# Hybrid S5 and RWKV block with gated merge and squared-ReLU feed-forward

A Trainium2 kernel in Tile, and a series of changes to it. Each change is traced through the code, then its result is given.

The kernel runs four phases over 2048 rows: `phase_a` normalises the input, projects it and is handed the S5 buffers, `phase_b` runs the RWKV recurrence and the gate projections, `phase_c` applies the GLU, merges the branches and adds the residual, and `phase_d` computes the feed-forward and the final norm. Operands of the dense projections are split into a high and a low F32R part, and `mm3` accumulates three products of them in one PSUM bank. Intermediate results pass between phases through DRAM tiles such as `h_d` and `x1_d`. Python generators, `weave`, `robin` and the `Late` queue fix the written order, and under `tc.manual_schedule()` each engine follows that order. Slots of tagged tiles and generated semaphores order the engines against each other.

## The inputs

The reference program's inputs, by name, type and shape:

~~~text
x: float32 [1, 2048, 1024]
norm1_g: float32 [1, 1024]
w_in: float32 [1, 1024, 4352]
lam_re: float32 [1, 32, 64]
lam_im: float32 [1, 32, 64]
log_dt: float32 [1, 32]
b_re: float32 [1, 32, 64, 16]
b_im: float32 [1, 32, 64, 16]
c_re: float32 [1, 32, 16, 64]
c_im: float32 [1, 32, 16, 64]
d_skip: float32 [1, 512]
w_glu: float32 [1, 512, 512]
b_glu: float32 [1, 512]
mu_rwkv: float32 [1, 1792]
w0: float32 [1, 512]
w2: float32 [1, 64, 512]
a0: float32 [1, 512]
a2: float32 [1, 64, 512]
g2: float32 [1, 128, 512]
k_k: float32 [1, 512]
k_a: float32 [1, 512]
r_k: float32 [1, 8, 64]
lnx_g: float32 [1, 512]
lnx_b: float32 [1, 512]
w_branch: float32 [1, 1024, 1024]
w_out: float32 [1, 1024, 1024]
norm2_g: float32 [1, 1024]
w_ff1: float32 [1, 1024, 4096]
w_ff2: float32 [1, 4096, 1024]
norm_f_g: float32 [1024]
~~~

## The kernel

This version passes the check below. Parts that the changes do not touch are left out, as marked.

~~~python
import math
from contextlib import ExitStack
import numpy as np
import concourse.bass as bass
import concourse.tile as tile
from concourse import mybir
from concourse._compat import with_exitstack
F32 = mybir.dt.float32
F32R = mybir.dt.float32r
U32 = mybir.dt.uint32
I32 = mybir.dt.int32
ACTF = mybir.ActivationFunctionType
ALU = mybir.AluOpType
PSUM = bass.MemoryType.PSUM
DRAM = bass.MemoryType.DRAM
S = 2048
DM = 1024
NK = DM // 128
WT = 512
NW = S // WT
KAPPA = math.exp(-0.5)
VEC = ["norm1_g", "mu_rwkv", "norm2_g", "b_glu", "w0", "a0", "k_k", "k_a", "r_k", "lnx_g", "lnx_b"]
VEC_N = {"norm1_g": 8, "mu_rwkv": 14, "norm2_g": 8}
VOFF = {}
# ... lines 25 to 28 left out
NVEC = _o
CST = [("ident", 128), ("r7", 16), ("bo", 128), ("bo64", 128), ("cent", 128), ("msi", 128),
       ("lvl", 320), ("i64", 64), ("rst", 512)]
COFF = {}
# ... lines 33 to 36 left out
NCST = _o
NCST_A = 144
def shape_constants():
    c = np.zeros((128, NCST), np.float32)
    def put(n, a):
        o, w = COFF[n]
        c[:, o:o + w] = a
# ... lines 44 to 58 left out
    put("rst", np.tile((np.arange(128) % 64 != 0).astype(np.float32), 4)[None, :])
    return np.concatenate([c, lv[0].astype(np.float32)], 1)
NCST_T = NCST + 64
def weave(main, *others, ratio=1):
    others = [g for g in others if g is not None]
    for _ in main:
        for _ in range(ratio):
            for g in list(others):
                if next(g, StopIteration) is StopIteration:
                    others.remove(g)
    for g in others:
        for _ in g:
            pass
def robin(*gens):
    gens = [g for g in gens if g is not None]
    live = [g for g in gens if not getattr(g, "side", False)]
    while live:
        for g in list(gens):
            if next(g, StopIteration) is StopIteration:
                gens.remove(g)
                if g in live:
                    live.remove(g)
class Side:
    side = True
    def __init__(self, g):
        self.g = g
    def __next__(self):
        return next(self.g)
    def __iter__(self):
        return self
class Late:
    def __init__(self, n=1):
        self.q, self.n = [], n
    def put(self, f):
        self.q.append(f)
        while len(self.q) > self.n:
            self.q.pop(0)()
    def flush(self):
        while self.q:
            self.q.pop(0)()
def mm3(nc, ps, wh, wl, xh, xl, start, stop):
    nc.tensor.matmul(ps, wh, xl, start=start, stop=False)
    nc.tensor.matmul(ps, wl, xh, start=False, stop=False)
    nc.tensor.matmul(ps, wh, xh, start=False, stop=stop)
class Net:
    pass
def split_const(x, n):
    parts = []
    for i in range(n):
        if i < n - 1:
            m, e = math.frexp(x)
            p = math.ldexp(round(m * 512), e - 9)
        else:
            p = x
        parts.append(p)
        x -= p
    return parts
def rms_scale(nc, pool, K, xt, name, sq):
    ss = pool.tile([128, 1], F32, tag="ss", name=f"ss{name}")
    nc.scalar.activation(sq, xt, ACTF.Square, accum_out=ss)
    rs = pool.tile([128, 1], F32, tag="rs", name=f"rs{name}")
    nc.gpsimd.tensor_scalar(rs, ss, 1.0 / DM, 1e-6, op0=ALU.mult, op1=ALU.add)
    rq = pool.tile([128, 1], F32, tag="rq", name=f"rq{name}")
    nc.gpsimd.tensor_tensor(rq, rs, K.mhalf, op=ALU.pow)
    return rq
def s5_stream(tc, nc, K, io, u_d, z_d, pool, ps):
    NP = 2
    st = pool.tile([128, 32], F32, name="lam")
    nc.sync.dma_start(st, io["lam"])
    ldt = pool.tile([128, 16], F32, name="ldt")
    for e in range(2):
        nc.sync.dma_start(ldt[64 * e:64 * e + 64, :], io["ldt"][e:e + 1, :].partition_broadcast(64))
    bc = pool.tile([128, 4, 16, 16], F32, name="bc")
    nc.sync.dma_start(bc, io["bc"])
    dsk = pool.tile([128, 512], F32, name="dsk")
    nc.sync.dma_start(dsk, io["dsk"].partition_broadcast(128))
    yield
    def t16(n):
        return pool.tile([128, 16], F32, name=n)
    V = nc.vector
# ... lines 139 to 141 left out
    MAGIC = 12582912.0
    en, er, ep, ex = t16("en"), t16("er"), t16("ep"), t16("ex")
    ei = [pool.tile([128, 16], I32, name=f"ei{i}") for i in range(2)]
# ... lines 145 to 185 left out
    PW = pool.tile([128, 2, 9, 16], F32, name="PW")
    PR = pool.tile([128, 2, 9, 16], F32, name="PR")
    A8 = pool.tile([128, 2, 16, 16], F32, name="A8")
    NI = pool.tile([128, 2, 16, 16], F32, name="NI")
# ... lines 190 to 194 left out
    def cmul(orr, oi, ar, ai, br, bi):
        V.tensor_tensor(c1, ai, bi, op=ALU.mult)
        V.tensor_tensor(c2, ai, br, op=ALU.mult)
        V.tensor_tensor(orr, ar, br, op=ALU.mult)
        V.tensor_tensor(oi, ar, bi, op=ALU.mult)
        V.tensor_tensor(orr, orr, c1, op=ALU.subtract)
        V.tensor_tensor(oi, oi, c2, op=ALU.add)
# ... lines 202 to 226 left out
    bb = pool.tile([128, 2, 16, 16], F32, name="bb")
    t256 = pool.tile([128, 16, 16], F32, tag="tg", name="t256")
# ... lines 229 to 236 left out
    CB = pool.tile([128, 2, NP, 2, 16], F32, name="CB")
    FB = pool.tile([128, 2, NP, 2, 8, 16], F32, name="FB")
    X = pool.tile([128, 2, NP, 257], F32, name="X")
    TZ = pool.tile([128, 8, 2 * NP, 16], F32, name="TZ")
# ... lines 241 to 245 left out
    def s5ps(n):
        return ps.tile([128, 512], F32, tag="s5", name=n)
    def prev_x(c0):
        return X[:, :, :, c0:c0 + 128]
    for q in range(16 // NP):
# ... lines 251 to 253 left out
        ut = pool.tile([128, 2, 8, fw], F32, tag="ut", name=f"ut{q}")
        for hf in range(2):
            nc.sync.dma_start(ut[:, hf], u_d.rearrange("(h c t) f -> h c t f", h=2, t=8)[hf, :, :, f0:f0 + fw])
        G = pool.tile([128, 2, NP, 8, 16], F32, tag="G", name=f"G{q}")
        tg = pool.tile([128, NP, 8, 16], F32, tag="tg", name=f"tg{q}")
        shp = [128, NP, 8, 16]
        def pw(a, i, lo):
            return a[:, i, lo:lo + 8, p0:p0 + NP].rearrange("p t g -> p g t").unsqueeze(3).to_broadcast(shp)
        def mb(a, i):
            return a[:, i, p0:p0 + NP, :].unsqueeze(2).to_broadcast(shp)
# ... lines 264 to 273 left out
        F0 = pool.tile([128, 2, NP, 8, 16], F32, tag="F0", name=f"F0{q}")
# ... lines 275 to 292 left out
        E = pool.tile([128, 2, NP, 128], F32, tag="E", name=f"E{q}")
# ... lines 294 to 299 left out
        KK = pool.tile([128, 2 * NP, 16], F32, tag="KK", name=f"KK{q}")
# ... lines 301 to 306 left out
        ug = pool.tile([128, 2, 2 * NP, 8, 16], F32, tag="ug", name=f"ug{q}")
# ... lines 308 to 310 left out
        uT = pool.tile([128, 2 * NP, 256], F32, tag="uT", name=f"uT{q}")
# ... lines 312 to 328 left out
        XB = X[:, :, :, 1:257].rearrange("p r g (b i) -> p r g b i", i=16)
        m1 = pool.tile([128, 2, NP, 16], F32, tag="m1", name=f"m1{q}")
        m2 = pool.tile([128, 2, NP, 16], F32, tag="m2", name=f"m2{q}")
        def cof(a, ri, k, n):
            return a[:, ri, k, p0:p0 + NP].unsqueeze(2).to_broadcast([128, NP, n])
        def caxpy(dst, src, k, n, d1, d2):
            for ri in range(2):
                V.tensor_tensor(d1[:, ri, :, 0:n], src[ri], cof(A8, 0, k, n), op=ALU.mult)
                V.tensor_tensor(d2[:, ri, :, 0:n], src[1 - ri], cof(NI, ri, k, n), op=ALU.mult)
            V.tensor_tensor(d1[:, :, :, 0:n], d1[:, :, :, 0:n], d2[:, :, :, 0:n], op=ALU.add)
            V.tensor_tensor(dst, dst, d1[:, :, :, 0:n], op=ALU.add)
# ... lines 340 to 347 left out
        f1 = pool.tile([128, 15, 15], F32, tag="f1", name=f"f1{q}")
        f2 = pool.tile([128, 15, 15], F32, tag="f2", name=f"f2{q}")
        for g in range(NP):
            for ri in range(2):
                def pwb(a, r):
                    return a[:, r, 0:15, p0 + g].unsqueeze(1).to_broadcast([128, 15, 15])
                def car(r):
                    return XB[:, r, g, 0:15, 15:16].to_broadcast([128, 15, 15])
# ... lines 356 to 361 left out
        zt = pool.tile([128, 2, 8, fw], F32, tag="ut", name=f"zt{q}")
# ... lines 363 to 378 left out
def phase_a(tc, nc, K, io, u_d, pm_d, h_d, z_d):
    with ExitStack() as st:
        hpool = st.enter_context(tc.tile_pool(name="a_h", bufs=1))
        psm = st.enter_context(tc.tile_pool(name="a_psm", bufs=4, space=PSUM))
        pss = st.enter_context(tc.tile_pool(name="a_pss", bufs=4, space=PSUM))
        HH = [hpool.tile([128, NK, S // 2], F32R, name=f"hh{i}") for i in range(2)]
        HL = [hpool.tile([128, NK, S // 2], F32R, name=f"hl{i}") for i in range(2)]
        g1 = K.vec("norm1_g")
        with ExitStack() as s2:
            np_ = s2.enter_context(tc.tile_pool(name="a_n", bufs=2))
            wuh = np_.tile([128, 4, NK, 128], F32R, name="wuh", bufs=1)
            wul = np_.tile([128, 4, NK, 128], F32R, name="wul", bufs=1)
            def norm_window(w):
                xn = []
                for i in range(4):
                    t = 4 * w + i
                    xt = np_.tile([128, DM], F32, tag="xt", name=f"xt{t}")
                    nc.sync.dma_start(xt, io["x"][128 * t:128 * t + 128, :])
                    xs = np_.tile([128, DM], F32, tag="xn", name=f"xn{t}", bufs=5)
# ... lines 398 to 402 left out
                for k in range(NK):
                    pt = pss.tile([128, 512], F32, tag="s5", name=f"pt{w}_{k}")
# ... lines 405 to 414 left out
            def do_spill():
                while spill:
                    w = spill.pop(0)
                    o = 512 * (w % 2)
                    nc.sync.dma_start(h_d[0, w], HH[w // 2][:, :, o:o + 512].bitcast(F32))
                    nc.sync.dma_start(h_d[1, w], HL[w // 2][:, :, o:o + 512].bitcast(F32))
            def u_half(h):
                late = Late()
                for t in range(8):
                    pu = psm.tile([128, 512], F32, tag="mm", name=f"u{h}_{t}")
                    for k in range(NK):
                        lh = HH[h][:, k, :].rearrange("p (c t) -> p c t", t=8)[:, :, t]
                        ll = HL[h][:, k, :].rearrange("p (c t) -> p c t", t=8)[:, :, t]
                        rh, rl = wuh[:, :, k, :], wul[:, :, k, :]
                        nc.tensor.matmul(pu, lh, rl, start=(k == 0), stop=False)
                        nc.tensor.matmul(pu, ll, rh, start=False, stop=False)
                        nc.tensor.matmul(pu, lh, rh, start=False, stop=(k == NK - 1))
                        if k == 3:
                            yield
                    us = np_.tile([128, 512], F32, tag="us", name=f"us{h}_{t}")
                    nc.scalar.copy(us, pu)
                    late.put(lambda t=t, us=us: nc.sync.dma_start(
                        u_d.rearrange("(h c t) f -> h c t f", h=2, t=8)[h, :, t, :], us))
                    yield
                late.flush()
            def wu_load():
                for m in range(4):
                    wr = np_.tile([128, NK, 128], F32, tag="wur", name=f"wur{m}")
                    nc.sync.dma_start(wr, io["win"][m])
                    nc.vector.tensor_copy(wuh[:, m], wr)
                    nc.gpsimd.tensor_tensor(wul[:, m], wr, wuh[:, m], op=ALU.subtract)
                    yield
            weave(norm_window(0))
            weave(norm_window(1), wu_load())
            def rest():
                yield from norm_window(2)
                yield from norm_window(3)
            weave(u_half(0), rest())
            do_spill()
            weave(u_half(1))
        wp = st.enter_context(tc.tile_pool(name="a_w", bufs=2))
        sp = st.enter_context(tc.tile_pool(name="a_s5", bufs=1))
        mu = K.vec("mu_rwkv")
        om = wp.tile([128, 14], F32, name="om", bufs=1)
        nc.vector.tensor_scalar(om, mu, -1.0, 1.0, op0=ALU.mult, op1=ALU.add)
        def load(m):
            wr = wp.tile([128, NK, 128], F32, tag="wr", name=f"wr{m}")
            nc.sync.dma_start(wr, io["win"][m])
            wh = wp.tile([128, NK, 128], F32R, tag="wh", name=f"wh{m}")
            wl = wp.tile([128, NK, 128], F32R, tag="wl", name=f"wl{m}")
            nc.scalar.copy(wh, wr)
            nc.gpsimd.tensor_tensor(wl, wr, wh, op=ALU.subtract)
            return wh, wl
        def dense():
            nxt = load(4)
            late = Late()
            for m in range(4, 18):
                wh, wl = nxt
# ... lines 473 to 476 left out
                for w in range(NW):
                    pp = psm.tile([128, 512], F32, tag="mm", name=f"p{m}_{w}")
# ... lines 479 to 484 left out
                    sg = wp.tile([128, 512], F32, tag="sg", name=f"sg{m}_{w}", bufs=3)
# ... lines 486 to 491 left out
                    if w < NW - 1:
                        last = wp.tile([128, 1], F32, tag="lc", name=f"lc{m}_{w}")
# ... lines 494 to 499 left out
def phase_b(tc, nc, K, io, pm_d, ob_d, h_d, gt_d):
    V, A, P, T = nc.vector, nc.scalar, nc.gpsimd, nc.tensor
    NS = S // 128
    with ExitStack() as st:
        cp = st.enter_context(tc.tile_pool(name="b_c", bufs=1))
        ep = st.enter_context(tc.tile_pool(name="b_e", bufs=1))
        xp = st.enter_context(tc.tile_pool(name="b_x", bufs=3))
        ip = st.enter_context(tc.tile_pool(name="b_i", bufs=1))
        gw = st.enter_context(tc.tile_pool(name="b_w", bufs=1))
        psd = st.enter_context(tc.tile_pool(name="b_pd", bufs=2, space=PSUM))
        psg = st.enter_context(tc.tile_pool(name="b_pg", bufs=2, space=PSUM))
        psi = st.enter_context(tc.tile_pool(name="b_pi", bufs=2, space=PSUM))
        psc = st.enter_context(tc.tile_pool(name="b_pc", bufs=1, space=PSUM))
        psy = st.enter_context(tc.tile_pool(name="b_py", bufs=1, space=PSUM))
        ct = cp.tile([128, NCST_T], F32, name="cstb")
        nc.sync.dma_start(ct, io["cst"])
        def cst(n):
            o, w = COFF[n]
            return ct[:, o:o + w]
# ... lines 519 to 525 left out
        lora = cp.tile([128, 512], F32, name="lora")
        nc.sync.dma_start(lora, io["lora"])
        g2 = cp.tile([128, 512], F32, name="g2")
# ... lines 529 to 531 left out
        ika = cp.tile([128, 4], F32, name="ika")
        V.tensor_scalar(ika, k_a, -1.0, 1.0, op0=ALU.mult, op1=ALU.add)
        geps = cp.tile([128, 1], F32, name="geps")
        P.memset(geps, 64e-5)
        cmid = cp.tile([128, 4, 2 * NS + 1], F32, name="cmid")
        eend = cp.tile([128, 4, 2 * NS + 1], F32, name="eend")
        gam = cp.tile([128, 4, 2 * NS + 1], F32, name="gam")
        P.memset(eend, 0.0)
        SB = [cp.tile([128, 4, 128], F32, name=f"SB{i}") for i in range(2)]
        for t in SB:
            P.memset(t, 0.0)
        def gps(n):
            return psg.tile([128, 512], F32, tag="g", name=n)
        D = [dict() for _ in range(NS)]
        def load(s):
            d = D[s]
            for i, n in enumerate(("rm", "km", "vm")):
                d[n] = xp.tile([128, 4, 128], F32, tag=n, name=f"{n}{s}", bufs=3 if n == "vm" else 2)
                nc.sync.dma_start(d[n], pm_d[512 * i:512 * i + 512, 128 * s:128 * s + 128].rearrange(
                    "(h p) t -> p h t", p=128))
            d["xl"] = ep.tile([128, 2, 128], F32, tag="xl", name=f"xl{s}", bufs=2)
            nc.sync.dma_start(d["xl"], pm_d[1536:1792, 128 * s:128 * s + 128].rearrange("(h p) t -> p h t", p=128))
        def fl(a):
            return a.rearrange("p h t -> p (h t)")
        def elem(s):
# ... lines 557 to 562 left out
            def tmp(n):
                return ep.tile([128, 4, 128], F32, tag=n, name=f"{n}{s}")
            A.activation(xl[0:64, 1, :], xl[0:64, 1, :], ACTF.Tanh)
            sg = xp.tile([128, 128], F32, tag="sgx", name=f"sgx{s}", bufs=3)
# ... lines 567 to 575 left out
            sig, aa = tmp("sig"), xp.tile([128, 4, 128], F32, tag="aa", name=f"aa{s}", bufs=2)
# ... lines 577 to 605 left out
            for h in range(4):
                kf = ep.tile([128, 128], F32, tag=f"kf{h}", name=f"kf{s}_{h}")
# ... lines 608 to 612 left out
            AR = xp.tile([128, 4, 2, 128], F32, tag="AR", name=f"AR{s}")
# ... lines 614 to 635 left out
            kt = xp.tile([128, 4, 128], F32, tag="kt", name=f"kt{s}", bufs=2)
            V.tensor_tensor(fl(kt), fl(km), fl(e3), op=ALU.mult)
            d["kt"] = kt
            bv = xp.tile([128, 4, 128], F32, tag="bv", name=f"bv{s}", bufs=3)
# ... lines 640 to 642 left out
        def inv(s):
            d = D[s]
            AR, bt, kt, vm = d["AR"], d["bt"], d["kt"], d["vm"]
            VU = ip.tile([128, 2, 512], F32, tag="VU", name=f"VU{s}", bufs=2)
            KB = ip.tile([128, 2, 512], F32, tag="KB", name=f"KB{s}", bufs=2)
            TM = [ip.tile([128, 4, 2, 2, 64], F32, tag=f"TM{c}", name=f"TM{c}_{s}", bufs=2) for c in range(2)]
# ... lines 649 to 662 left out
            Y = ip.tile([128, 8, 64], F32, tag="Y", name=f"Y{s}", bufs=2)
            X = ip.tile([128, 8, 64], F32, tag="X", name=f"X{s}", bufs=1)
# ... lines 665 to 697 left out
            MV = ip.tile([128, 512], F32, tag="MV", name=f"MV{s}", bufs=2)
# ... lines 699 to 702 left out
        def levels(s, bs):
            d = D[s]
            TM, X, Y = d["TM"], d["X"], d["Y"]
            for b in bs:
                pp = psi.tile([128, 512], F32, tag="i", name=f"P{s}_{b}")
# ... lines 708 to 712 left out
                Ps = ip.tile([128, 8, 64], F32, tag="Ps", name=f"Ps{s}_{b}", bufs=2)
                A.copy(Ps.rearrange("p h t -> p (h t)"), pp)
                yield
                dp = psi.tile([128, 512], F32, tag="i", name=f"D{s}_{b}")
# ... lines 717 to 725 left out
        def chain(s):
            d = D[s]
            AR, VU, KB, TM, Y, MV = d["AR"], d["VU"], d["KB"], d["TM"], d["Y"], d["MV"]
            yp = psy.tile([128, 512], F32, tag="y", name=f"y{s}")
            for c in range(2):
# ... lines 731 to 733 left out
                rp = psc.tile([128, 512], F32, tag="c", name=f"R{n}")
                for h in range(4):
                    T.matmul(rp[tc_, 128 * h:128 * h + 128], AR[:, h, 0, tc_], S0[:, h, :], start=True, stop=True)
                R = ip.tile([128, 512], F32, tag="R", name=f"Rs{n}", bufs=2)
                V.tensor_tensor(R[tc_, :], rp[tc_, :], MV[tc_, :], op=ALU.add)
                yield
                up = psc.tile([128, 512], F32, tag="c", name=f"U{n}")
# ... lines 741 to 745 left out
                if n < 2 * NS - 1:
                    sp = psc.tile([128, 512], F32, tag="c", name=f"S{n}")
# ... lines 748 to 767 left out
            ys = ip.tile([128, 512], F32, tag="ys", name=f"ys{s}", bufs=2)
            A.copy(ys, yp)
            y2 = ip.tile([128, 512], F32, tag="y2", name=f"y2{s}")
# ... lines 771 to 794 left out
        def gates():
            late = Late()
            def loadw(m):
                wr = gw.tile([128, NK, 128], F32, tag="wr", name=f"gwr{m}")
                nc.sync.dma_start(wr, io["win"][18 + m % 16])
                wh = gw.tile([128, NK, 128], F32R, tag="wh", name=f"gwh{m}", bufs=2)
                wl = gw.tile([128, NK, 128], F32R, tag="wl", name=f"gwl{m}", bufs=2)
                A.copy(wh, wr)
                P.tensor_tensor(wl, wr, wh, op=ALU.subtract)
                return wh, wl
            nxt = None
            for w in range(NW):
                hs = []
                for k in range(NK):
                    r = []
                    for i in range(2):
                        t = gw.tile([128, 512], F32R, tag=f"h{i}{k}", name=f"gh{w}_{i}{k}")
# ... lines 812 to 818 left out
                for m in range(16):
# ... lines 820 to 823 left out
                    pp = psd.tile([128, 512], F32, tag="d", name=f"gp{j}")
# ... lines 825 to 828 left out
                    sg = gw.tile([128, 512], F32, tag="sg", name=f"gs{j}", bufs=2)
                    A.copy(sg, pp)
                    late.put(lambda m=m, w=w, sg=sg: nc.sync.dma_start(
                        gt_d[128 * m:128 * m + 128, 512 * w:512 * w + 512], sg))
                    yield
            late.flush()
        gg = Side(gates())
        for i in range(NS + 2):
            robin(elem(i) if i < NS else None, gg,
                  chain(i - 2) if i >= 2 else None,
                  inv(i - 1) if 0 <= i - 1 < NS else None)
        for _ in gg:
            pass
def phase_c(tc, nc, K, io, z_d, oa_d, ob_d, gt_d, x1_d):
    V, A, P, T = nc.vector, nc.scalar, nc.gpsimd, nc.tensor
    with ExitStack() as st:
        psm = st.enter_context(tc.tile_pool(name="c_m", bufs=8, space=PSUM))
        wp = st.enter_context(tc.tile_pool(name="c_w", bufs=1))
        wbh = wp.tile([128, 8, NK, 128], F32R, name="wbh")
        wbl = wp.tile([128, 8, NK, 128], F32R, name="wbl")
        def bank(n):
            return psm.tile([128, 512], F32, tag="m", name=n)
        def load_wbr():
            for f in range(8):
                wr = wp.tile([128, NK, 128], F32, tag="wr", name=f"wbr{f}", bufs=2)
                nc.sync.dma_start(wr, io["wbr"][f])
                A.copy(wbh[:, f], wr)
                P.tensor_tensor(wbl[:, f], wr, wbh[:, f], op=ALU.subtract)
                yield
        op = st.enter_context(tc.tile_pool(name="c_o", bufs=1))
        def loado(w):
            r = []
            ts = slice(512 * w, 512 * w + 512)
            for i, src in enumerate((oa_d, ob_d)):
                t = op.tile([128, 4, 512], F32, tag="or", name=f"or{w}_{i}", bufs=2)
                nc.sync.dma_start(t, src[:, ts].rearrange("(k p) t -> p k t", p=128))
                r.append(t)
            return r
        def splito(w, r):
            oh = op.tile([128, 8, 512], F32R, tag="oh", name=f"oh{w}")
            ol = op.tile([128, 8, 512], F32R, tag="ol", name=f"ol{w}")
            cur[:] = [oh, ol]
            for k in range(8):
                A.copy(oh[:, k], r[k // 4][:, k % 4])
                V.tensor_tensor(ol[:, k], r[k // 4][:, k % 4], oh[:, k], op=ALU.subtract)
                yield
        cur = []
        with ExitStack() as s2:
            gp = s2.enter_context(tc.tile_pool(name="c_g", bufs=2))
            wgh = gp.tile([128, 4, 512], F32R, name="wgh", bufs=1)
            wgl = gp.tile([128, 4, 512], F32R, name="wgl", bufs=1)
            bg = K.vec("b_glu")
            def loadz(w):
                zs = []
                for i in range(4):
                    zt = gp.tile([128, 512], F32, tag="zt", name=f"zt{w}_{i}", bufs=8)
                    nc.sync.dma_start(zt, z_d[512 * w + 128 * i:512 * w + 128 * i + 128, :])
                    zs.append(zt)
                return zs
            def tr(w, zs):
                z32 = gp.tile([128, 4, 512], F32, tag="z32", name=f"z32{w}")
                zh = gp.tile([128, 4, 512], F32R, tag="zh", name=f"zh{w}")
                zl = gp.tile([128, 4, 512], F32R, tag="zl", name=f"zl{w}")
                for k in range(4):
                    pt = bank(f"zt{w}_{k}")
                    for i in range(4):
                        T.transpose(pt[:, 128 * i:128 * i + 128], zs[i][:, 128 * k:128 * k + 128], K.ident)
                    A.copy(zh[:, k], pt)
                    V.tensor_copy(z32[:, k], pt)
                    P.tensor_tensor(zl[:, k], z32[:, k], zh[:, k], op=ALU.subtract)
                return z32, zh, zl
            late = Late()
            def glu():
                zs = loadz(0)
                wr = [wp.tile([128, NK, 128], F32, tag="wr", name=f"wgr{k}", bufs=2) for k in range(2)]
                for k in range(2):
                    wr[k] = wr[k].rearrange("p a b -> p (a b)").rearrange("p (k n) -> p k n", k=2)
                    nc.sync.dma_start(wr[k], io["wglu"][:, 2 * k:2 * k + 2])
                nz = loadz(1)
                zc = tr(0, zs)
                for k in range(4):
                    A.copy(wgh[:, k], wr[k // 2][:, k % 2])
                    V.tensor_tensor(wgl[:, k], wr[k // 2][:, k % 2], wgh[:, k], op=ALU.subtract)
                yield
                for w in range(NW):
                    z32, zh, zl = zc
                    for m in range(4):
                        pp = bank(f"g{w}_{m}")
                        for k in range(4):
                            ws = slice(128 * m, 128 * m + 128)
                            mm3(nc, pp, wgh[:, k, ws], wgl[:, k, ws], zh[:, k], zl[:, k], k == 0, k == 3)
                        sg = gp.tile([128, 512], F32, tag="sg", name=f"sg{w}_{m}", bufs=3)
                        A.activation(sg, pp, ACTF.Sigmoid, bias=bg[:, m:m + 1])
                        V.tensor_tensor(sg, sg, z32[:, m], op=ALU.mult)
                        late.put(lambda w=w, m=m, sg=sg: nc.sync.dma_start(
                            oa_d[128 * m:128 * m + 128, 512 * w:512 * w + 512], sg))
                        if m == 1 and w + 1 < NW:
                            zc = tr(w + 1, nz)
                            if w + 2 < NW:
                                nz = loadz(w + 2)
                        if w == NW - 1:
                            if m == 0:
                                sp = splito(0, loado(0))
                            for _ in range(2):
                                next(sp)
                        yield
            weave(glu(), load_wbr())
            late.flush()
        xp = st.enter_context(tc.tile_pool(name="c_x", bufs=2))
        def loadg(f, w):
            ts = slice(512 * w, 512 * w + 512)
            r = []
            for i in range(2):
                t = xp.tile([128, 512], F32, tag=f"g{i}", name=f"g{i}_{w}_{f}", bufs=2)
                nc.sync.dma_start(t, gt_d[1024 * i + 128 * f:1024 * i + 128 * f + 128, ts])
                r.append(t)
            return r
        def loadw(n, k):
            wr = xp.tile([128, 512], F32, tag="wor", name=f"wor{n}_{k}", bufs=2)
            nc.sync.dma_start(wr, io["wout"][n % 2, k])
            wh = xp.tile([128, 512], F32R, tag="woh", name=f"woh{n}_{k}", bufs=3)
            wl = xp.tile([128, 512], F32R, tag="wol", name=f"wol{n}_{k}", bufs=3)
            A.copy(wh, wr)
            P.tensor_tensor(wl, wr, wh, op=ALU.subtract)
            return wh, wl
        late = Late(4)
        gts = loadg(0, 0)
        for w in range(NW):
# ... lines 957 to 959 left out
            mh = [xp.tile([128, 512], F32R, tag=f"mh{f}", name=f"mh{w}_{f}", bufs=1) for f in range(8)]
            ml = [xp.tile([128, 512], F32R, tag=f"ml{f}", name=f"ml{w}_{f}", bufs=1) for f in range(8)]
# ... lines 962 to 981 left out
            for n in range(2):
                po = [bank(f"o{w}_{n}_{i}") for i in range(4)]
                xs = []
                for k in range(8):
                    wh, wl = wq.pop(0)
                    j = 8 * n + k + 2
                    if j < 16:
                        wq.append(loadw(j // 8, j % 8))
                    next(sp, None)
                    if k == 4:
                        late.flush()
                    if k >= 4:
                        i = k - 4
                        t0 = 512 * w + 128 * i
                        xt = xp.tile([128, 512], F32, tag="xt", name=f"xt{w}_{n}_{i}", bufs=4)
                        nc.sync.dma_start(xt, io["x"][t0:t0 + 128, 512 * n:512 * n + 512])
                        xs.append(xt)
                    for i in range(4):
                        mm3(nc, po[i], mh[k][:, 128 * i:128 * i + 128], ml[k][:, 128 * i:128 * i + 128], wh, wl,
                            k == 0, k == 7)
                for i in range(4):
                    t0 = 512 * w + 128 * i
                    V.tensor_tensor(xs[i], xs[i], po[i], op=ALU.add)
                    jk = xp.tile([128, 512], F32, tag="jk", name=f"cj{w}_{n}_{i}", bufs=1)
                    A.activation(jk, xs[i], ACTF.Square, accum_out=K.ss[:, n, 4 * w + i:4 * w + i + 1])
                    late.put(lambda t0=t0, n=n, xt=xs[i]: nc.sync.dma_start(
                        x1_d[t0:t0 + 128, 512 * n:512 * n + 512], xt))
            rw = K.rq[:, 4 * w:4 * w + 4]
            P.tensor_tensor(rw, K.ss[:, 0, 4 * w:4 * w + 4], K.ss[:, 1, 4 * w:4 * w + 4], op=ALU.add)
            P.tensor_scalar(rw, rw, 1.0 / DM, 1e-6, op0=ALU.mult, op1=ALU.add)
            P.tensor_tensor(rw, rw, K.mhalf.to_broadcast([128, 4]), op=ALU.pow)
        late.flush()
def phase_d(tc, nc, K, io, x1_d, out):
    V, A, P, T = nc.vector, nc.scalar, nc.gpsimd, nc.tensor
    HS = S // 2
    NT = HS // 128
    FB = 2
    NF = 32
    with ExitStack() as st:
        ps1 = st.enter_context(tc.tile_pool(name="d_1", bufs=4, space=PSUM))
        ps2 = st.enter_context(tc.tile_pool(name="d_2", bufs=4, space=PSUM))
        hp = st.enter_context(tc.tile_pool(name="d_h", bufs=1))
        wp = st.enter_context(tc.tile_pool(name="d_w", bufs=2))
        xp = st.enter_context(tc.tile_pool(name="d_x", bufs=2))
        g2 = K.vec("norm2_g")
        nfg = hp.tile([128, DM], F32, name="nfg")
        nc.sync.dma_start(nfg, io["nfg"].partition_broadcast(128))
        def load1(m):
            wr = wp.tile([128, NK, 128], F32, tag="w1r", name=f"w1r{m}", bufs=1)
            nc.sync.dma_start(wr, io["w1"][m % NF])
            wh = wp.tile([128, NK, 128], F32R, tag="w1h", name=f"w1h{m}")
            wl = wp.tile([128, NK, 128], F32R, tag="w1l", name=f"w1l{m}")
            A.copy(wh, wr)
            P.tensor_tensor(wl, wr, wh, op=ALU.subtract)
            return wh, wl
        def load2(m, eng=V):
            wr = wp.tile([128, DM], F32, tag="w2r", name=f"w2r{m}", bufs=1)
            nc.sync.dma_start(wr, io["w2"][m % NF])
            wh = wp.tile([128, DM], F32R, tag="w2h", name=f"w2h{m}", bufs=3)
            wl = wp.tile([128, DM], F32R, tag="w2l", name=f"w2l{m}", bufs=3)
            A.copy(wh, wr)
            eng.tensor_tensor(wl, wr, wh, op=ALU.subtract)
            return wh, wl
        def norm(half, hh, hl):
            for wi in range(2):
                hh.append(hp.tile([128, NK, 512], F32R, tag=f"hh{wi}", name=f"hh{half}_{wi}"))
                hl.append(hp.tile([128, NK, 512], F32R, tag=f"hl{wi}", name=f"hl{half}_{wi}"))
                xn = []
                for i in range(4):
                    t = 4 * wi + i
                    r0 = half * HS + 128 * t
                    xs = xp.tile([128, DM], F32, tag="xn", name=f"dxn{half}_{t}", bufs=4)
                    nc.sync.dma_start(xs, x1_d[r0:r0 + 128, :])
                    xn.append(xs)
                yield
                for i in range(4):
                    rq = K.rq[:, 8 * half + 4 * wi + i:8 * half + 4 * wi + i + 1]
                    if half == 0 and i % 2:
                        V.tensor_scalar(xn[i], xn[i], rq, None, op0=ALU.mult)
                    else:
                        A.activation(xn[i], xn[i], ACTF.Copy, scale=rq)
                    if i % 2:
                        yield
                for k in range(NK):
                    pt = ps2.tile([128, 512], F32, tag="2", name=f"dpt{half}_{wi}_{k}")
                    for i in range(4):
                        T.transpose(pt[:, 128 * i:128 * i + 128], xn[i][:, 128 * k:128 * k + 128], K.ident)
                    A.activation(hh[wi][:, k], pt, ACTF.Copy, scale=g2[:, k:k + 1])
                    V.scalar_tensor_tensor(hl[wi][:, k], pt, g2[:, k:k + 1], hh[wi][:, k], op0=ALU.mult,
                                           op1=ALU.subtract)
                    if k % 2:
                        yield
        late = Late(1)
        nxt = [load1(0)]
        def half_block(half, hh, hl, nrm, tail):
            def mid(m):
                return (hp.tile([128, HS], F32R, tag=f"mh{m % (2 * FB)}", name=f"mh{half}_{m}"),
                        hp.tile([128, HS], F32R, tag=f"ml{m % (2 * FB)}", name=f"ml{half}_{m}"))
            def more(m):
                gm = half * NF + m + 1
                if gm < 2 * NF:
                    nxt.append(load1(gm))
            def ff1(m, wi, w1, md):
                wh, wl = w1
                pp = ps1.tile([128, 512], F32, tag="1", name=f"f{half}_{m}_{wi}")
                for k in range(NK):
                    mm3(nc, pp, wh[:, k], wl[:, k], hh[wi][:, k], hl[wi][:, k], k == 0, k == NK - 1)
                r = xp.tile([128, 512], F32, tag="r", name=f"r{half}_{m}_{wi}")
                A.activation(r, pp, ACTF.Relu)
                ws = slice(512 * wi, 512 * wi + 512)
                P.tensor_tensor(r, r, r, op=ALU.mult)
                A.copy(md[0][:, ws], r)
                V.tensor_tensor(md[1][:, ws], r, md[0][:, ws], op=ALU.subtract)
            def fin(t):
                jk = xp.tile([128, DM], F32, tag="jk", name=f"fj{half}_{t}", bufs=1)
                rq = rms_scale(nc, xp, K, acc[t], f"e{half}_{t}", jk)
                if half == 0:
                    A.activation(acc[t], acc[t], ACTF.Copy, scale=rq)
                    P.tensor_tensor(acc[t], acc[t], nfg, op=ALU.mult)
                else:
                    V.scalar_tensor_tensor(acc[t], acc[t], rq, nfg, op0=ALU.mult, op1=ALU.mult)
                r0 = half * HS + 128 * t
                late.put(lambda r0=r0, a=acc[t]: nc.sync.dma_start(out[r0:r0 + 128, :], a))
            def ff2(mids, ws2, last):
                for t in range(NT):
                    tsl = slice(128 * t, 128 * t + 128)
                    for n in range(2):
                        ns = slice(512 * n, 512 * n + 512)
                        pp = ps2.tile([128, 512], F32, tag="2", name=f"s{half}_{t}_{n}")
                        for j in range(FB):
                            mm3(nc, pp, mids[j][0][:, tsl], mids[j][1][:, tsl], ws2[j][0][:, ns], ws2[j][1][:, ns],
                                j == 0, j == FB - 1)
                        V.tensor_tensor(acc[t][:, ns], acc[t][:, ns], pp, op=ALU.add)
                    if last and t:
                        fin(t - 1)
                    yield
                if last:
                    fin(NT - 1)
            acc = []
            prev = None
            for b in range(NF // FB):
                ms = [b * FB + j for j in range(FB)]
                mids = [mid(m) for m in ms]
                if b == 0:
                    w1 = [nxt.pop(0)]
                    for m in ms[1:]:
                        if not nxt:
                            more(m - 1)
                        w1.append(nxt.pop(0))
                    for j, m in enumerate(ms):
                        ff1(m, 0, w1[j], mids[j])
                        for _ in range(2 if j == 0 else 9):
                            next(nrm, None)
                    for j, m in enumerate(ms):
                        ff1(m, 1, w1[j], mids[j])
                        if j == 0:
                            more(ms[-1])
                    late.flush()
                    for t in range(NT):
                        acc.append(hp.tile([128, DM], F32, tag=f"acc{t}", name=f"acc{half}_{t}"))
                        r0 = half * HS + 128 * t
                        nc.sync.dma_start(acc[t], x1_d[r0:r0 + 128, :])
                else:
                    for j, m in enumerate(ms):
                        w1 = nxt.pop(0)
                        more(m)
                        for wi in range(2):
                            ff1(m, wi, w1, mids[j])
                if prev is not None:
                    if b < NF // FB - 1:
                        for _ in ff2(*prev, False):
                            pass
                    else:
                        ws2 = [load2(half * NF + ms[0])]
                        if half == 0:
                            more(NF)
                        for t, _ in enumerate(ff2(*prev, False)):
                            if t == NT - 1:
                                ws2.append(load2(half * NF + ms[1], P))
                            next(tail, None)
                        for _ in ff2(mids, ws2, True):
                            next(tail, None)
                if b < NF // FB - 1:
                    prev = (mids, [load2(half * NF + m) for m in ms])
        hs = [([], []), ([], [])]
        n0 = norm(0, *hs[0])
        n1 = norm(1, *hs[1])
        for _ in range(7):
            next(n0)
        half_block(0, *hs[0], n0, n1)
        half_block(1, *hs[1], n1, iter(()))
        late.flush()
def setup(tc, nc, st, io):
    K = Net()
    cp = st.enter_context(tc.tile_pool(name="glob", bufs=1))
    ca = cp.tile([128, NCST_A], F32, name="csta")
    nc.sync.dma_start(ca, io["cst"][:, 0:NCST_A])
    vec = cp.tile([128, NVEC], F32, name="vec")
    nc.sync.dma_start(vec, io["vec"])
    K.ident = ca[:, 0:128]
    K.r7 = ca[:, 128:144]
    K.mhalf = cp.tile([128, 1], F32, name="mhalf")
    nc.gpsimd.memset(K.mhalf, -0.5)
    K.ss = cp.tile([128, 2, 16], F32, name="ss1")
    K.rq = cp.tile([128, 16], F32, name="rq1")
    K.vec = lambda n: vec[:, VOFF[n]:VOFF[n] + VEC_N.get(n, 4)]
    return K
def lay_out(inputs):
    f = {k: np.asarray(v) for k, v in inputs.items()}
    o = {}
    c = np.ascontiguousarray
    def cols(a):
        return a.reshape(-1, 128).T
    o["x"] = c(f["x"].reshape(S, DM))
    o["vec"] = c(np.concatenate([cols(f[n].reshape(-1)) for n in VEC], 1))
    o["win"] = c(f["w_in"][0].reshape(8, 128, 34, 128).transpose(2, 1, 0, 3))
    o["wglu"] = c(f["w_glu"][0].reshape(4, 128, 512).transpose(1, 0, 2))
    o["wbr"] = c(f["w_branch"][0].reshape(8, 128, 8, 128).transpose(2, 1, 0, 3))
    o["wout"] = c(f["w_out"][0].reshape(8, 128, 2, 512).transpose(2, 0, 1, 3))
    o["w1"] = c(f["w_ff1"][0].reshape(8, 128, 32, 128).transpose(2, 1, 0, 3))
    o["w2"] = c(f["w_ff2"][0].reshape(32, 128, 1024))
    o["lam"] = c(np.concatenate([cols(f["lam_re"].reshape(-1)), cols(f["lam_im"].reshape(-1))], 1))
    o["ldt"] = c(f["log_dt"].reshape(16, 2).T)
    o["dsk"] = c(f["d_skip"].reshape(1, 512))
    def ep(a):
        return a.reshape(16, 128, 16).transpose(1, 0, 2)
    o["bc"] = c(np.stack([ep(f["b_re"][0]), ep(f["b_im"][0]), ep(f["c_re"][0].transpose(0, 2, 1)),
                          ep(f["c_im"][0].transpose(0, 2, 1))], 1))
    o["lora"] = c(np.concatenate([f["w2"][0], f["a2"][0]], 0))
    o["g2"] = c(f["g2"][0])
    o["nfg"] = c(f["norm_f_g"].reshape(1, DM))
    o["cst"] = shape_constants()
    return o
@with_exitstack
def tile_hybrid_block(ctx: ExitStack, tc: tile.TileContext, io: dict, out: bass.AP):
    nc = tc.nc
    dp = ctx.enter_context(tc.tile_pool(name="dram", bufs=1, space=DRAM))
    u_d = dp.tile([S, 512], F32, name="u_d")
    pm_d = dp.tile([1792, S], F32, name="pm_d")
    gt_d = dp.tile([2 * DM, S], F32, name="gt_d")
    h_d = dp.tile([2, NW, 128, NK, WT], F32, name="h_d")
    z_d = dp.tile([S, 512], F32, name="z_d")
    ob_d = dp.tile([512, S], F32, name="ob_d")
    oa_d = dp.tile([512, S], F32, name="oa_d")
    x1_d = dp.tile([S, DM], F32, name="x1_d")
    with tc.manual_schedule():
        K = setup(tc, nc, ctx, io)
# ... lines 1229 to 1232 left out
_OUTS = [((S, DM), 'float32')]
def kernel(**inputs):
    import concourse.bacc as _bacc
    from concourse.bass_utils import run_bass_kernel_spmd as _run
    nc = _bacc.Bacc("TRN2", target_bir_lowering=False, num_devices=1)
    laid = lay_out(inputs)
    arrays, io = {}, {}
    for name, a in laid.items():
        arrays[f"in_{name}_dram"] = a
        io[name] = nc.dram_tensor(f"in_{name}_dram", a.shape, mybir.dt.from_np(a.dtype), kind="ExternalInput").ap()
    out = nc.dram_tensor("out_0_dram", _OUTS[0][0], F32, kind="ExternalOutput").ap()
# ... lines 1244 to 1248 left out
~~~

## The check

Each version is built for the chip and then run in the instruction-level simulator with its race detector on. The run must end, and the outputs must be finite and agree with the reference within bounds. A version can fail by a data race (a PSUM bank conflict among them), a semaphore race, a deadlock, NaN or inf, wrong values, a read of memory that it has not written, or a refusal by the build. The simulator fills memory that was never written with NaN and refuses most reads of bytes that still belong to an earlier tile. Tile gives a tile its slot at its first write; tiles of one tag take their slots in the order in which the code first writes them, while other ready work may be reordered; a deadlock over slots is found when the kernel is built.

## Change 1, to the kernel above

~~~diff
--- before.py
+++ after.py
@@ -1002,14 +1002,8 @@
                 for i in range(4):
                     t0 = 512 * w + 128 * i
                     V.tensor_tensor(xs[i], xs[i], po[i], op=ALU.add)
-                    jk = xp.tile([128, 512], F32, tag="jk", name=f"cj{w}_{n}_{i}", bufs=1)
-                    A.activation(jk, xs[i], ACTF.Square, accum_out=K.ss[:, n, 4 * w + i:4 * w + i + 1])
                     late.put(lambda t0=t0, n=n, xt=xs[i]: nc.sync.dma_start(
                         x1_d[t0:t0 + 128, 512 * n:512 * n + 512], xt))
-            rw = K.rq[:, 4 * w:4 * w + 4]
-            P.tensor_tensor(rw, K.ss[:, 0, 4 * w:4 * w + 4], K.ss[:, 1, 4 * w:4 * w + 4], op=ALU.add)
-            P.tensor_scalar(rw, rw, 1.0 / DM, 1e-6, op0=ALU.mult, op1=ALU.add)
-            P.tensor_tensor(rw, rw, K.mhalf.to_broadcast([128, 4]), op=ALU.pow)
         late.flush()
 def phase_d(tc, nc, K, io, x1_d, out):
     V, A, P, T = nc.vector, nc.scalar, nc.gpsimd, nc.tensor
@@ -1034,13 +1028,13 @@
             A.copy(wh, wr)
             P.tensor_tensor(wl, wr, wh, op=ALU.subtract)
             return wh, wl
-        def load2(m, eng=V):
+        def load2(m):
             wr = wp.tile([128, DM], F32, tag="w2r", name=f"w2r{m}", bufs=1)
             nc.sync.dma_start(wr, io["w2"][m % NF])
             wh = wp.tile([128, DM], F32R, tag="w2h", name=f"w2h{m}", bufs=3)
             wl = wp.tile([128, DM], F32R, tag="w2l", name=f"w2l{m}", bufs=3)
             A.copy(wh, wr)
-            eng.tensor_tensor(wl, wr, wh, op=ALU.subtract)
+            V.tensor_tensor(wl, wr, wh, op=ALU.subtract)
             return wh, wl
         def norm(half, hh, hl):
             for wi in range(2):
@@ -1052,20 +1046,18 @@
                     r0 = half * HS + 128 * t
                     xs = xp.tile([128, DM], F32, tag="xn", name=f"dxn{half}_{t}", bufs=4)
                     nc.sync.dma_start(xs, x1_d[r0:r0 + 128, :])
-                    xn.append(xs)
+                    jk = xp.tile([128, DM], F32, tag="jk", name=f"jk{half}_{t}", bufs=1)
+                    rq = rms_scale(nc, xp, K, xs, f"d{half}_{t}", jk)
+                    xn.append((xs, rq))
                 yield
                 for i in range(4):
-                    rq = K.rq[:, 8 * half + 4 * wi + i:8 * half + 4 * wi + i + 1]
-                    if half == 0 and i % 2:
-                        V.tensor_scalar(xn[i], xn[i], rq, None, op0=ALU.mult)
-                    else:
-                        A.activation(xn[i], xn[i], ACTF.Copy, scale=rq)
+                    A.activation(xn[i][0], xn[i][0], ACTF.Copy, scale=xn[i][1])
                     if i % 2:
                         yield
                 for k in range(NK):
                     pt = ps2.tile([128, 512], F32, tag="2", name=f"dpt{half}_{wi}_{k}")
                     for i in range(4):
-                        T.transpose(pt[:, 128 * i:128 * i + 128], xn[i][:, 128 * k:128 * k + 128], K.ident)
+                        T.transpose(pt[:, 128 * i:128 * i + 128], xn[i][0][:, 128 * k:128 * k + 128], K.ident)
                     A.activation(hh[wi][:, k], pt, ACTF.Copy, scale=g2[:, k:k + 1])
                     V.scalar_tensor_tensor(hl[wi][:, k], pt, g2[:, k:k + 1], hh[wi][:, k], op0=ALU.mult,
                                            op1=ALU.subtract)
@@ -1095,11 +1087,7 @@
             def fin(t):
                 jk = xp.tile([128, DM], F32, tag="jk", name=f"fj{half}_{t}", bufs=1)
                 rq = rms_scale(nc, xp, K, acc[t], f"e{half}_{t}", jk)
-                if half == 0:
-                    A.activation(acc[t], acc[t], ACTF.Copy, scale=rq)
-                    P.tensor_tensor(acc[t], acc[t], nfg, op=ALU.mult)
-                else:
-                    V.scalar_tensor_tensor(acc[t], acc[t], rq, nfg, op0=ALU.mult, op1=ALU.mult)
+                V.scalar_tensor_tensor(acc[t], acc[t], rq, nfg, op0=ALU.mult, op1=ALU.mult)
                 r0 = half * HS + 128 * t
                 late.put(lambda r0=r0, a=acc[t]: nc.sync.dma_start(out[r0:r0 + 128, :], a))
             def ff2(mids, ws2, last):
@@ -1125,8 +1113,7 @@
                 if b == 0:
                     w1 = [nxt.pop(0)]
                     for m in ms[1:]:
-                        if not nxt:
-                            more(m - 1)
+                        more(m - 1)
                         w1.append(nxt.pop(0))
                     for j, m in enumerate(ms):
                         ff1(m, 0, w1[j], mids[j])
@@ -1134,9 +1121,8 @@
                             next(nrm, None)
                     for j, m in enumerate(ms):
                         ff1(m, 1, w1[j], mids[j])
-                        if j == 0:
-                            more(ms[-1])
-                    late.flush()
+                        if j == FB - 1:
+                            more(m)
                     for t in range(NT):
                         acc.append(hp.tile([128, DM], F32, tag=f"acc{t}", name=f"acc{half}_{t}"))
                         r0 = half * HS + 128 * t
@@ -1152,14 +1138,9 @@
                         for _ in ff2(*prev, False):
                             pass
                     else:
-                        ws2 = [load2(half * NF + ms[0])]
-                        if half == 0:
-                            more(NF)
-                        for t, _ in enumerate(ff2(*prev, False)):
-                            if t == NT - 1:
-                                ws2.append(load2(half * NF + ms[1], P))
-                            next(tail, None)
-                        for _ in ff2(mids, ws2, True):
+                        ws2 = [load2(half * NF + m) for m in ms]
+                        weave(ff2(*prev, False), tail)
+                        for i, _ in enumerate(ff2(mids, ws2, True)):
                             next(tail, None)
                 if b < NF // FB - 1:
                     prev = (mids, [load2(half * NF + m) for m in ms])
@@ -1182,8 +1163,6 @@
     K.r7 = ca[:, 128:144]
     K.mhalf = cp.tile([128, 1], F32, name="mhalf")
     nc.gpsimd.memset(K.mhalf, -0.5)
-    K.ss = cp.tile([128, 2, 16], F32, name="ss1")
-    K.rq = cp.tile([128, 16], F32, name="rq1")
     K.vec = lambda n: vec[:, VOFF[n]:VOFF[n] + VEC_N.get(n, 4)]
     return K
 def lay_out(inputs):
~~~

The change drops the `K.ss`/`K.rq` statistics of `phase_c`, computes them with `rms_scale` in `norm`, removes the `late.flush()` before the `acc` loads, and makes both last-block `load2` calls before `ff2(*prev, False)`. Two things are to be checked: whether the three slots of `w2h` and `w2l` can serve that order, and whether each half-0 `acc` store is issued ahead of the reload needing its slot.

Tags `w2h` and `w2l` have `bufs=3`. The last block of half 0 begins with indices 28 and 29 held for `ff2(*prev, False)`. `ws2 = [load2(half * NF + m) for m in ms]` gives index 30 the third slot, so `A.copy(wh, wr)` for index 31 waits until that `ff2` has finished its matmuls on 28. Under `tc.manual_schedule()` Vector meets the `wl` subtraction for 31 before any `acc` add of that `ff2`, and the Trainium skill's PSUM page calls VectorE's queue strict FIFO.

Rows t = 0 and 1 fill the four slots of tag `"2"`. Row 2 needs an add to free one; the add stands behind the subtraction, the subtraction waits for the copy, and the copy waits for matmuls through t = 7. The circle is closed. Scalar is parked too, so half 1's first four `xn` tiles stay held and the sync queue stops at the fifth.

At the second place `Late(1)` keeps the store of `acc[7]` while half 1's load needs that single slot. This is a second fault, but those loads are written after the blocked block, so the first is met first.

Verdict: it deadlocks.

Result: the version deadlocked.

~~~text
DeadlockException: Deadlock detected!
Tile s0_2_0_23279 (needed by I-23280, InstMatmult from kernel.py::100) is waiting for a slot of tag '2' of pool 'd_2' (bufs=4); all of that tag's slots are held by s0_0_0_23207, s0_0_1_23215, s0_1_0_23261, s0_1_1_23269.
Tile w2h31_23203 (needed by I-23205, InstTensorCopy from kernel.py::1036) is waiting for a slot of tag 'w2h' of pool 'd_w' (bufs=3); all of that tag's slots are held by w2h28_23049, w2h29_23055, w2h30_23197.
Tile dxn1_4_23435 (needed by I-23436, InstDMACopy from kernel.py::1048) is waiting for a slot of tag 'xn' of pool 'd_x' (bufs=4); all of that tag's slots are held by dxn1_0_23225, dxn1_1_23234, dxn1_2_23243, dxn1_3_23252.
If the tiles on a line above must be live at the same time, raise bufs= for their tag or give some of them another tag.
[cut]
~~~

## Change 2, to the kernel above

~~~diff
--- before.py
+++ after.py
@@ -1002,14 +1002,8 @@
                 for i in range(4):
                     t0 = 512 * w + 128 * i
                     V.tensor_tensor(xs[i], xs[i], po[i], op=ALU.add)
-                    jk = xp.tile([128, 512], F32, tag="jk", name=f"cj{w}_{n}_{i}", bufs=1)
-                    A.activation(jk, xs[i], ACTF.Square, accum_out=K.ss[:, n, 4 * w + i:4 * w + i + 1])
                     late.put(lambda t0=t0, n=n, xt=xs[i]: nc.sync.dma_start(
                         x1_d[t0:t0 + 128, 512 * n:512 * n + 512], xt))
-            rw = K.rq[:, 4 * w:4 * w + 4]
-            P.tensor_tensor(rw, K.ss[:, 0, 4 * w:4 * w + 4], K.ss[:, 1, 4 * w:4 * w + 4], op=ALU.add)
-            P.tensor_scalar(rw, rw, 1.0 / DM, 1e-6, op0=ALU.mult, op1=ALU.add)
-            P.tensor_tensor(rw, rw, K.mhalf.to_broadcast([128, 4]), op=ALU.pow)
         late.flush()
 def phase_d(tc, nc, K, io, x1_d, out):
     V, A, P, T = nc.vector, nc.scalar, nc.gpsimd, nc.tensor
@@ -1034,13 +1028,13 @@
             A.copy(wh, wr)
             P.tensor_tensor(wl, wr, wh, op=ALU.subtract)
             return wh, wl
-        def load2(m, eng=V):
+        def load2(m):
             wr = wp.tile([128, DM], F32, tag="w2r", name=f"w2r{m}", bufs=1)
             nc.sync.dma_start(wr, io["w2"][m % NF])
             wh = wp.tile([128, DM], F32R, tag="w2h", name=f"w2h{m}", bufs=3)
             wl = wp.tile([128, DM], F32R, tag="w2l", name=f"w2l{m}", bufs=3)
             A.copy(wh, wr)
-            eng.tensor_tensor(wl, wr, wh, op=ALU.subtract)
+            V.tensor_tensor(wl, wr, wh, op=ALU.subtract)
             return wh, wl
         def norm(half, hh, hl):
             for wi in range(2):
@@ -1052,20 +1046,18 @@
                     r0 = half * HS + 128 * t
                     xs = xp.tile([128, DM], F32, tag="xn", name=f"dxn{half}_{t}", bufs=4)
                     nc.sync.dma_start(xs, x1_d[r0:r0 + 128, :])
-                    xn.append(xs)
+                    jk = xp.tile([128, DM], F32, tag="jk", name=f"jk{half}_{t}", bufs=1)
+                    rq = rms_scale(nc, xp, K, xs, f"d{half}_{t}", jk)
+                    xn.append((xs, rq))
                 yield
                 for i in range(4):
-                    rq = K.rq[:, 8 * half + 4 * wi + i:8 * half + 4 * wi + i + 1]
-                    if half == 0 and i % 2:
-                        V.tensor_scalar(xn[i], xn[i], rq, None, op0=ALU.mult)
-                    else:
-                        A.activation(xn[i], xn[i], ACTF.Copy, scale=rq)
+                    A.activation(xn[i][0], xn[i][0], ACTF.Copy, scale=xn[i][1])
                     if i % 2:
                         yield
                 for k in range(NK):
                     pt = ps2.tile([128, 512], F32, tag="2", name=f"dpt{half}_{wi}_{k}")
                     for i in range(4):
-                        T.transpose(pt[:, 128 * i:128 * i + 128], xn[i][:, 128 * k:128 * k + 128], K.ident)
+                        T.transpose(pt[:, 128 * i:128 * i + 128], xn[i][0][:, 128 * k:128 * k + 128], K.ident)
                     A.activation(hh[wi][:, k], pt, ACTF.Copy, scale=g2[:, k:k + 1])
                     V.scalar_tensor_tensor(hl[wi][:, k], pt, g2[:, k:k + 1], hh[wi][:, k], op0=ALU.mult,
                                            op1=ALU.subtract)
@@ -1095,11 +1087,7 @@
             def fin(t):
                 jk = xp.tile([128, DM], F32, tag="jk", name=f"fj{half}_{t}", bufs=1)
                 rq = rms_scale(nc, xp, K, acc[t], f"e{half}_{t}", jk)
-                if half == 0:
-                    A.activation(acc[t], acc[t], ACTF.Copy, scale=rq)
-                    P.tensor_tensor(acc[t], acc[t], nfg, op=ALU.mult)
-                else:
-                    V.scalar_tensor_tensor(acc[t], acc[t], rq, nfg, op0=ALU.mult, op1=ALU.mult)
+                V.scalar_tensor_tensor(acc[t], acc[t], rq, nfg, op0=ALU.mult, op1=ALU.mult)
                 r0 = half * HS + 128 * t
                 late.put(lambda r0=r0, a=acc[t]: nc.sync.dma_start(out[r0:r0 + 128, :], a))
             def ff2(mids, ws2, last):
@@ -1125,8 +1113,7 @@
                 if b == 0:
                     w1 = [nxt.pop(0)]
                     for m in ms[1:]:
-                        if not nxt:
-                            more(m - 1)
+                        more(m - 1)
                         w1.append(nxt.pop(0))
                     for j, m in enumerate(ms):
                         ff1(m, 0, w1[j], mids[j])
@@ -1134,8 +1121,8 @@
                             next(nrm, None)
                     for j, m in enumerate(ms):
                         ff1(m, 1, w1[j], mids[j])
-                        if j == 0:
-                            more(ms[-1])
+                        if j == FB - 1:
+                            more(m)
                     late.flush()
                     for t in range(NT):
                         acc.append(hp.tile([128, DM], F32, tag=f"acc{t}", name=f"acc{half}_{t}"))
@@ -1153,12 +1140,9 @@
                             pass
                     else:
                         ws2 = [load2(half * NF + ms[0])]
-                        if half == 0:
-                            more(NF)
-                        for t, _ in enumerate(ff2(*prev, False)):
-                            if t == NT - 1:
-                                ws2.append(load2(half * NF + ms[1], P))
+                        for _ in ff2(*prev, False):
                             next(tail, None)
+                        ws2.append(load2(half * NF + ms[1]))
                         for _ in ff2(mids, ws2, True):
                             next(tail, None)
                 if b < NF // FB - 1:
@@ -1182,8 +1166,6 @@
     K.r7 = ca[:, 128:144]
     K.mhalf = cp.tile([128, 1], F32, name="mhalf")
     nc.gpsimd.memset(K.mhalf, -0.5)
-    K.ss = cp.tile([128, 2, 16], F32, name="ss1")
-    K.rq = cp.tile([128, 16], F32, name="rq1")
     K.vec = lambda n: vec[:, VOFF[n]:VOFF[n] + VEC_N.get(n, 4)]
     return K
 def lay_out(inputs):
~~~

The change moves the row statistics from `phase_c` into `norm` through `rms_scale`, simplifies `fin`, and issues the last block's second `load2` after `ff2(*prev, False)`. Two things are to be checked: whether the two `rq` slots serve the four tiles `norm` holds, beside those of `fin`, without a cycle of waits, and whether the `w2h` and `w2l` slots are free when that `load2` needs them.

`ss`, `rs` and `rq` have two slots each. Scalar's order in `norm` is Square 0 to 3, then Copy 0 to 3. Pool's `rq` 2 waits for Copy 0, which stands behind Squares 2 and 3; from Pool those need only the `rs` steps of rows 0 and 1, which stand earlier there. In half 0, `range(2 if j == 0 else 9)` issues Copies 0 and 1 before the next `ff1`, so Pool reaches that `ff1`'s squaring of `r`.

In half 0's last block the eighth `next(tail, None)` issues the second window's statistics, the ninth Copies 0 and 1. Then comes `fin(0)`, whose `rq` waits for Copy 2 of the tenth. Scalar reaches Copy 2 after `fin(0)`'s Square, whose `ss` slot row 2's `rs` has freed. Neither of them needs `fin(0)`'s `rq`, so no circle closes.

Of the three `w2h` slots, index 30 takes that of 27, last read in the preceding block's `ff2`. Index 31 takes that of 28, last read at t = 7. The loop over `ff2(*prev, False)` ends before `ws2.append(load2(half * NF + ms[1]))`, so those matmuls and the adds draining tag `"2"` stand ahead. `late.flush()` still precedes the `acc` loads.

Verdict: it passes the check.

Result: the version passed the check.

## Change 3, to the kernel above

~~~diff
--- before.py
+++ after.py
@@ -1224,7 +1224,7 @@
     ob_d = dp.tile([512, S], F32, name="ob_d")
     oa_d = dp.tile([512, S], F32, name="oa_d")
     x1_d = dp.tile([S, DM], F32, name="x1_d")
-    with tc.manual_schedule():
+    if True:
         K = setup(tc, nc, ctx, io)
         phase_a(tc, nc, K, io, u_d, pm_d, h_d, z_d)
         phase_b(tc, nc, K, io, pm_d, ob_d, h_d, gt_d)
~~~

The change replaces `with tc.manual_schedule():` by `if True:`, so that Tile's scheduler orders the instructions of all phases. Two things are to be checked: whether every read of a DRAM tile such as `x1_d` or `h_d` stays behind the stores that fill it, and whether slots of tags such as `w2h` and `rq` can be handed on without a cycle under the scheduler's order.

`x1_d` and `h_d` are made by `dp.tile`, so their accesses are tracked like those of any tile, and a read depends on each earlier written store of the same bytes. `phase_c` ends with `late.flush()`, which writes out the last `x1_d` stores before `phase_d` names its loads. `do_spill()` writes the `h_d` stores inside `phase_a`, before `phase_b` receives `h_d`. The edge becomes a wait on the store's semaphore; the Trainium skill's DMA page states that the full count of 16 means the data has landed. Each read stays behind its stores.

`w2h` has three slots. In the last block index 30 takes that of 27, and index 31 is loaded at `t == NT - 1`, after the last matmul on 28. `rq` has two slots, and each `fin` reads its own `rq` before it ends, two calls before that slot is wanted. Deferred stores are flushed before the `acc` loads and, at `k == 4`, before new `xt` tiles.

Each of these slot waits and data edges points to earlier written work. For the other tags, dropping the engine order takes waits away and adds none: the data edges stay, and tiles of a tag still take slots in written order, so no tile loses its slot to a later one. The kernel above ends under the tighter order, so no cycle closes under the looser one.

Verdict: it passes the check.

Result: the version passed the check.

## Change 4, on top of change 2

~~~diff
--- before.py
+++ after.py
@@ -1123,7 +1123,6 @@
                         ff1(m, 1, w1[j], mids[j])
                         if j == FB - 1:
                             more(m)
-                    late.flush()
                     for t in range(NT):
                         acc.append(hp.tile([128, DM], F32, tag=f"acc{t}", name=f"acc{half}_{t}"))
                         r0 = half * HS + 128 * t
~~~

The change removes the `late.flush()` that stood in `half_block` before the `acc` tiles are allocated and loaded from `x1_d`. Two things are to be checked: whether the store that `late` still holds from `fin` in half 0 can be issued before the half-1 load that needs the same `acc` slot, and whether every queued store reaches `out` by the closing `late.flush()` of `phase_d`.

`late = Late(1)` keeps one entry, since `put` issues the oldest only when the queue exceeds one. In half 0 the eight `fin` calls put eight stores; after `fin(NT - 1)` seven are issued and the store of `acc[7]` remains queued. Pool `d_h` has `bufs=1`, so half 1's tile of tag `acc7` needs the slot of half 0's, which is given back only after its last access, that store.

Block 0 of half 1 now goes from its `ff1` calls straight to `nc.sync.dma_start(acc[t], x1_d[r0:r0 + 128, :])`. For t = 0 to 6 the earlier stores stand ahead on the sync queue. For t = 7 the load needs the slot, the slot needs the store, and the store is written only by the next `put`, in half 1's `fin(0)` in block 15. Under `tc.manual_schedule()` the sync queue holds that store behind the load that waits for it. The circle has one slot and no way out.

At the second place the count is complete: sixteen puts, fifteen issued by later puts and the last by the closing `late.flush()`. No store is lost from the queue, but the last nine stand behind the blocked load on the sync queue.

Verdict: it deadlocks.

Result: the version deadlocked.

~~~text
DeadlockException: Deadlock detected!
Tile acc1_7_23880 (needed by I-23881, InstDMACopy from kernel.py::1129) is waiting for a slot of tag 'acc7' of pool 'd_h' (bufs=1); all of that tag's slots are held by acc0_7_19181.
If the tiles on a line above must be live at the same time, raise bufs= for their tag or give some of them another tag.
  line 1225, in kernel: with tile.TileContext(nc) as tc:
~~~
